# A change to a kernel

A Trainium2 kernel in Tile. Each change is traced through the code before it is run; then its result is given, and at the end why.

## The inputs

From the reference program:

~~~python
D_MODEL = 1024
BATCH = 1
SEQ = 256
DEPTH = 2
N_MIXERS = 2
N_MLSTM = (DEPTH + 1) // 2
N_HGRN = DEPTH // 2
CHUNK = 64
M_HEADS = 8
M_DV = D_MODEL // M_HEADS
M_DQK = M_DV // 2
M_QK = M_HEADS * M_DQK
M_V = M_HEADS * M_DV
M_PROJ = 2 * M_QK + 2 * M_V + 2 * M_HEADS
CONV_K = 4
IGATE_CAP = 15.0
HG_EXPAND = 128
HG_HEADS = D_MODEL // HG_EXPAND
HG_DK = HG_EXPAND
HG_DV = D_MODEL // HG_HEADS
HG_PROJ = 2 * HG_HEADS * HG_DK + 2 * D_MODEL
D_FF = 2816
N_EXPERTS = 8
TOP_K = 2
D_FF_EXPERT = D_FF // 2
EPS = 1e-6
NEG = -1e30
F_FLOOR = 1e-30
DEPTH_2 = 1
MEM_LEN = 256
MOBA_HEADS = 8
MOBA_HEAD_DIM = 64
MOBA_BLOCK = 256
MOBA_TOPK = 3
FOX_HEADS = 8
FOX_HEAD_DIM = 64
MEM_HEADS = 4
MEM_HEAD_DIM = 128
Q_BLOCK = 128
ROPE_THETA = 500000.0
ROPE_FRACTION_DIV = 4
N_BRANCHES = 3
D_FF_2 = ((-((-8 * D_MODEL) // 3)) + 255) // 256 * 256
NORM_EPS = 1e-6
MOBA_WIDTH = MOBA_HEADS * MOBA_HEAD_DIM
FOX_WIDTH = FOX_HEADS * FOX_HEAD_DIM
MEM_WIDTH = MEM_HEADS * MEM_HEAD_DIM
def setup_inputs(seed=0):
    out = dict(first_inputs(seed))
    for name, value in second_inputs(seed + 1).items():
        if name != "x":
            out[name + "_2"] = value
    return out
def setup_inputs(seed=0):
    import zlib
    import numpy as np
    out = dict(_drawn_inputs(seed))
    spreads = {}
    factors = {'norm1_w': 3.685,
     'norm2_w': 2.859,
     'm_i_bias': 8.0,
     'm_conv_b': 8.0,
     'm_norm_w': 6.537,
     'h_norm_w': 4.588,
     'g_q_moba_2': 4.199,
     'g_k_moba_2': 5.651,
     'g_q_fox_2': 4.697,
     'g_k_fox_2': 4.615,
     'g_q_mem_2': 8.0,
     'g_k_mem_2': 8.0,
     'g_mem_2': 5.847,
     'b_forget_2': 32.272}
    for name, (base, spread) in spreads.items():
        noise = np.random.default_rng([zlib.crc32(name.encode()), seed]).standard_normal(out[name].shape)
        drawn = base * np.exp(spread * noise) if base else spread * noise
        out[name] = jnp.asarray(drawn.astype(out[name].dtype))
    for name, factor in factors.items():
        out[name] = (out[name] * factor).astype(out[name].dtype)
    return out
~~~

## The kernel

This version passes the check below. Parts that the changes do not touch are left out, as marked.

~~~python
from collections import deque
from contextlib import ExitStack, contextmanager
from functools import partial
import numpy as np
import concourse.bacc as bacc
import concourse.bass as bass
import concourse.tile as tile
from concourse import mybir
from concourse.bass_utils import run_bass_kernel_spmd
F32 = mybir.dt.float32
F32R = mybir.dt.float32r
BF16 = mybir.dt.bfloat16
I32 = mybir.dt.int32
U32 = mybir.dt.uint32
AF = mybir.ActivationFunctionType
ALU = mybir.AluOpType
AX = mybir.AxisListType
P = 128
S = 256
D = 1024
DC = D // P
EPS = 1e-6
WHOLE = {0, 1, 2, 12}
FF = 2816
NE = 8
FFE = 1408
BIG = 1e30
TINY = 2.0 ** -60
def _cols(v):
    v = np.asarray(v).reshape(-1, P)
    return np.ascontiguousarray(v.T)
def _padcol(v):
    out = np.zeros((P, 1), np.float32)
    out[: v.shape[0], 0] = v
    return out
def _constants():
# ... lines 37 to 52 left out
    for n in range(7):
        L = 1 << n
# ... lines 55 to 76 left out
_CST, _CSTOFF = _constants()
def _vectors(i):
    parts = {
# ... lines 80 to 94 left out
        "gq_fox": _cols(np.tile(i["g_q_fox_2"][0], 2)),
        "gk_fox": _cols(np.tile(i["g_k_fox_2"][0], 2)),
# ... lines 97 to 106 left out
    return np.ascontiguousarray(np.concatenate(list(parts.values()), axis=1)), off
def _by_chunk(w):
    return np.ascontiguousarray(np.asarray(w).reshape(DC, P, -1).transpose(1, 0, 2).reshape(P, -1))
def _gate_weights(w):
    out = np.zeros((D, 40), np.float32)
    out[:, 0:8] = w[:, 3072:3080]
    out[:, 32:40] = w[:, 3080:3088]
    return _by_chunk(out)
def _transposed(x):
    return np.ascontiguousarray(np.asarray(x).reshape(S, DC, P).transpose(2, 1, 0).reshape(P, DC * S))
class Kernel:
    def __init__(self, ctx, tc, a, voff, out, tap=None):
# ... lines 119 to 121 left out
        pool = lambda name, **k: ctx.enter_context(tc.tile_pool(name=name, bufs=1, **k))
# ... lines 123 to 129 left out
        self.tiles, self.wide = 0, False
# ... lines 131 to 133 left out
    def t(self, pool, shape, tag, bufs=1, dt=F32):
        self.uid += 1
        return pool.tile(shape, dt, tag=tag, name=f"{tag}_{self.uid}", bufs=bufs)
    def bank(self, tag="ps"):
        return self.t(self.pp, [P, 512], tag, 4)
    def mm(self, out, l, r, start):
        self.last_mm = self.nc.tensor.matmul(out, l, r, start=start, stop=True, skip_group_check=True).ins
    def mm3(self, out, l, r, start):
        self.mm(out, l[0], r[0], start)
        if len(l) == 1:
            return
        self.mm(out, l[0], r[1], False)
        self.mm(out, l[1], r[0], False)
    def act(self, out, in_, f, **k):
        return self.nc.scalar.activation(out, in_, f, **k)
    def stt(self, out, in0, scalar, in1, op0, op1):
        return self.nc.vector.scalar_tensor_tensor(out, in0=in0, scalar=scalar, in1=in1, op0=op0, op1=op1)
    def tt(self, out, a, b, op):
        return self.nc.vector.tensor_tensor(out, a, b, op=op)
    def ts(self, out, a, s1, op0, s2=None, op1=None):
        if op1 is None:
            self.nc.vector.tensor_scalar(out, a, s1, None, op0=op0)
        else:
            self.nc.vector.tensor_scalar(out, a, s1, s2, op0=op0, op1=op1)
    def split(self, hi, lo, src):
        return self.act(hi, src, AF.Copy), self.tt(lo, src, hi.bitcast(F32), ALU.subtract)
    def raw(self, src, tag="raw"):
        t = self.t(self.wp, list(src.shape), tag, self.raws[tag])
        self.last_dma = self.nc.sync.dma_start(t, src).ins
        return t
    def tiles_t(self, w, c0, n=512, nk=DC):
        wv = w.rearrange("(k p) n -> p k n", p=P)
        return [wv[:, k0 : k0 + 4, c0 : c0 + n] for k0 in range(0, nk, 4)]
# ... lines 167 to 169 left out
        def ffn(wg, wu, wd, n):
            late = []
            for c0 in range(0, n, 512):
                m = min(512, n - c0)
                yield from t(wg, c0, m) + t(wu, c0, m) + late
                wv = wd.rearrange("(f p) n -> p f n", p=P)
                late = [wv[:, f : min(f + 2, (c0 + m) // P), :] for f in range(c0 // P, (c0 + m) // P, 2)]
            yield from late
        def columns(name, *starts):
            for c0 in starts:
                yield from t(a[name], c0)
# ... lines 181 to 195 left out
    def load(self):
        src = next(self.plan, None)
        if src is not None:
            self.tiles += 1
            self.loaded.append(self.raw(src, "raw2" if self.wide and self.tiles % 3 == 0 else "raw"))
        return src is not None
    def prepare(self, n):
        while len(self.ready) < n and (self.loaded or self.load()):
            self.ready.append(self.parts(self.loaded.popleft()))
    def weights(self, ahead=True):
        self.prepare(1)
        hl = self.ready.popleft()
        if ahead:
            self.prepare(self.depth)
        return hl
    @contextmanager
    def behind(self, *instructions):
        with ExitStack() as es:
            for ins in instructions:
                es.enter_context(self.tc.issue_after(ins))
            yield
    def parts(self, raw):
        self.taken += 1
        if self.taken - 1 in WHOLE:
            return (raw,)
        first = self.hold.pop() if self.hold else ()
        return self.parts_of(raw, first if isinstance(first, tuple) and first else (first, first))
    def parts_of(self, raw, behind):
        shape = list(raw.shape)
        hi = self.t(self.wp, shape, "whi", 3, F32R)
        lo = self.t(self.wp, shape, "wlo", 3, F32R)
        n = shape[1]
        step = max(1, n // 2)
        for k, first in zip(range(0, n, step), behind):
            with self.behind(*first):
                self.split(hi[:, k : k + step, :], lo[:, k : k + step, :], raw[:, k : k + step, :])
        return hi, lo
    def cst(self, name):
        g, o, n = _CSTOFF[name]
        return self.csts[g][:, o : o + n]
    def load_cst(self, pool, g):
        src = self.a[f"cst_{g}"]
        self.csts[g] = self.t(pool, list(src.shape), f"cst_{g}")
        self.nc.scalar.dma_start(self.csts[g], src)
    def vec(self, name, lo=0, n=None):
        o, w = self.voff[name]
        return self.vect[:, o + lo : o + lo + (n or w - lo)]
# ... lines 243 to 255 left out
    def like(self, hl, act, k):
        return [x[:, k, :] for x in act] if len(hl) == 2 else (self.full[:, k, :],)
    def proj_t(self, act, n=512, nk=DC, between=None, ends=None):
        nb = n // P
        banks = [self.bank("acc").rearrange("p (a s) -> p a s", a=2) for _ in range((nb + 1) // 2)]
# ... lines 261 to 263 left out
            def product(k, cb):
                return (
                    banks[cb // 2][:, cb % 2, :],
                    [x[:, k, cb * P : (cb + 1) * P] for x in hl],
                    self.like(hl, act, k0 + k),
                    k0 + k == 0 and cb % 2 == 0,
                )
# ... lines 271 to 280 left out
        return banks
    def proj_tok(self, act, between=None):
        banks = [self.bank("acc") for _ in range(2)]
        for k0 in (0, 4):
            hl = self.weights()
            for k in range(4):
                for tt in range(2):
                    self.mm3(
                        banks[tt],
                        [x[:, tt * P : (tt + 1) * P] for x in self.like(hl, act, k0 + k)],
                        [x[:, k, :] for x in hl],
                        k0 + k == 0,
                    )
                if between:
                    between(0.25)
        return banks
# ... lines 297 to 310 left out
    def mean_rsqrt(self, pool, sums, n, tag):
        v = self.t(pool, list(sums.shape), tag + "v", 2)
        self.ts(v, sums, 1.0 / n, ALU.mult, EPS, ALU.add)
        return self.rsqrt(pool, v, tag)
    def spread(self, out, col, start):
        self.mm(out, col.to_broadcast([P, P]), self.cst("ident"), start)
    def token_sums(self, out, sq, start, by=None):
        by = self.cst("ones")[:, 0:1] if by is None else by
        for tt in range(2):
            self.mm(out[:, tt, :], sq[:, tt * P : (tt + 1) * P], by, start and tt == 0)
    def stat_begin(self, tag="ps", second=None, together=6):
        self.second, self.together = second, together
        self.stbank = self.bank(tag)
        self.st = self.stbank[:, 0 : 2 if second is None else 4].rearrange("p (a b) -> p a b", a=2)
        self.stn = 0
    def stat_add(self, chunk, c=0):
        self.square(chunk, c)()
    def square(self, chunk, c=0):
        n, self.stn = self.stn, self.stn + 1
        together, by = (self.together, None) if self.second is None else (1, self.second[:, c, :])
        sq = self.t(self.tp, [P, S], "sq", 4)
        self.act(sq, chunk, AF.Square)
        if n < together:
            if n > 0:
                self.last_add = self.nc.gpsimd.tensor_tensor(sq, self.squares, sq, op=ALU.add).ins
            self.squares = sq
            if n < together - 1:
                return lambda: None
        return lambda: self.token_sums(self.st, sq, n == together - 1, by)
    def stat_end(self, busy=False):
        r = self.stat_tokens()
        if busy:
            self.idle_products(5)
        ps = self.stat_spread(r)
        if busy:
            with self.behind(self.last_mm):
                self.idle_products(3)
        return ps
    def idle_products(self, n):
        for _ in range(n):
            self.mm(self.stbank[:, S:], self.cst("ident"), self.x[:, 0, :], True)
    def stat_tokens(self):
        n = 1 if self.second is None else 2
        v = self.t(self.tp, [P, 2, n], f"st{n}v", 2)
        self.ts(v[:, :, 0], self.st[:, :, 0], 1.0 / D, ALU.mult, EPS, ALU.add)
        if n == 2:
            self.ts(v[:, :, 1], v[:, :, 0], EPS, ALU.mult)
            self.stt(v[:, :, 1], self.st[:, :, 1], 1.0 / D, v[:, :, 1], ALU.mult, ALU.add)
        return self.rsqrt(self.tp, v, f"st{n}")
    def stat_spread(self, r):
        n = r.shape[2]
        ps = self.bank()[:, : n * S].rearrange("p (a s) -> p a s", a=n)
        for i in reversed(range(n)):
            for tt in range(2):
                self.spread(ps[:, i, tt * P : (tt + 1) * P], r[:, tt, i : i + 1], i == n - 1 and tt == 0)
        return ps[:, 0, :] if n == 1 else ps
    def act_tiles(self):
        return [self.t(self.cp, [P, DC, S], "act_hi", 1, F32R), self.t(self.cp, [P, DC, S], "act_lo", 1, F32R)]
# ... lines 369 to 386 left out
    def scaled(self, x, g, tiles=None):
        hi, lo = tiles or self.act_tiles()
        for c in range(DC):
            self.act(hi[:, c, :], x[:, c, :], AF.Copy, scale=g[:, c : c + 1])
            last = self.stt(lo[:, c, :], x[:, c, :], g[:, c : c + 1], hi[:, c, :].bitcast(F32), ALU.mult, ALU.subtract)
        self.last_normed = [last.ins]
        self.hold = [] if tiles else [[last.ins]] * 3
        return hi, lo
    def held_factor(self, ps):
        r = self.t(self.rest, [P, S], "factor")
        self.act(r, ps, AF.Copy)
        return r
    def ada_tile(self, layer, j, tag="raw2"):
        w = self.t(self.wp, [P, 2, D], tag, self.raws[tag])
        self.nc.sync.dma_start(w, self.a["ada_w"][layer, 2 * j : 2 * j + 2].rearrange("c p k -> p c k"))
        o = layer * 48 + 2 * j
        with self.behind(*self.ada_behind):
            for i in range(2):
                last = self.nc.vector.scalar_tensor_tensor(
                    w[:, i, :], in0=w[:, i, :], scalar=1.0, in1=self.cond, op0=ALU.mult, op1=ALU.mult,
                    accum_out=self.mod[:, o + i : o + i + 1],
                )
            self.tt(self.mod[:, o : o + 2], self.mod[:, o : o + 2], self.vec("ada_b", o, 2), ALU.add)
        return last.ins
    def ada_until(self, n):
        while self.ada_now < n:
            self.ada_tile(self.ada_now // 24, self.ada_now % 24)
            self.ada_now += 1
    def ada_step(self, amount):
        self.ada_owed += amount
        while self.ada_owed >= 1:
            self.ada_owed -= 1
            self.ada_until(min(self.ada_now + 1, 48))
# ... lines 420 to 424 left out
        def normed(chunks):
            for c in chunks:
                t = self.t(self.tp, [P, S], "sq", 4)
                self.stt(t, x[:, c, :], g[:, c : c + 1], r, ALU.mult, ALU.mult)
                self.act(self.full[:, c, :], t, AF.Identity, bias=shift[:, c : c + 1])
        for j in range(4):
            self.ada_tile(0, j, "raw2" if j % 2 else "raw")
            last = self.ada_tile(0, 4 + j, "raw")
# ... lines 433 to 448 left out
    def mod_part(self, layer, i):
        o = layer * 48 + i * 8
        return self.mod[:, o : o + 8]
    def gain(self, layer, i, w):
        g = self.t(self.cp, [P, 8], f"gain{layer}{i}", 1)
        self.stt(g, self.mod_part(layer, i), 1.0, w, ALU.add, ALU.mult)
        return g
    def resid(self, ps, c, gate):
        chunk = self.x[:, c, :]
        if gate is None:
            resid = self.tt(chunk, ps, chunk, ALU.add)
        else:
            resid = self.stt(chunk, ps, gate[:, c : c + 1], chunk, ALU.mult, ALU.add)
        self.last_resid = resid.ins
        return self.square(chunk)
    def out_proj(self, act, gate, between=None, also=None):
        self.stat_begin()
        self.depth = 2
        def chunk(ps, c):
            sums = self.resid(ps, c, gate)
            def products():
                if also:
                    also(c)
                sums()
            return products
        for g in range(2):
            self.proj_t(act, between=between, ends=lambda banks, cb: chunk(banks[cb // 2][:, cb % 2, :], 4 * g + cb))
    def ffn(self, act, gate=None, between=None, factor=None):
# ... lines 477 to 484 left out
                def product(j, cb):
                    return (
                        down[0][cb // 2][:, cb % 2, :],
                        [x[:, j, cb * P : (cb + 1) * P] for x in hl],
                        hs[i + j],
                        first and i + j == 0 and cb % 2 == 0,
                    )
# ... lines 492 to 505 left out
        with self.tc.tile_pool(name="ffn", bufs=1) as pool:
# ... lines 507 to 549 left out
    def conditions(self, pool):
        self.cond = self.t(pool, [P, D], "cond")
        for half in range(2):
            ps = self.bank()
            for i in range(4):
                self.spread(ps[:, i * P : (i + 1) * P], self.vec("c", half * 4 + i, 1), i == 0)
            self.act(self.cond[:, half * 512 : (half + 1) * 512], ps, AF.Silu)
    def load_small(self, pool, name, plain=False):
        src = self.a[name]
        n = src.shape[1] // DC
        w = self.t(pool, [P, DC * n], name)
        self.nc.scalar.dma_start(w, src)
        if plain:
            return (w.rearrange("p (k n) -> p k n", k=DC),)
        hl = [self.t(pool, [P, DC, n], name + x, 1, F32R) for x in "hl"]
        with self.behind(*self.last_normed):
            self.split(*[x.rearrange("p k n -> p (k n)") for x in hl], w)
        return hl
    def small(self, out, hl, act):
        for k in range(DC):
            self.mm3(out, [x[:, k, :] for x in hl], self.like(hl, act, k), k == 0)
    def head_norm(self, pool, banks, heads, dst, scale, gain=None, by=None):
        nc = self.nc
        hd = 512 // heads
        ss = self.t(pool, [P, 2, heads], f"ss{heads}", 2)
        for tt in range(2):
            sq = self.t(self.tp, [P, 512], "sg", 2)
            square = self.act(sq, banks[tt], AF.Square, scale=1.0 if by is None else by[:, tt, :])
            total = nc.vector.tensor_reduce(ss[:, tt, :], sq.rearrange("p (h d) -> p h d", h=heads), axis=AX.X, op=ALU.add)
        self.last_squares = square.ins, total.ins
        r = self.mean_rsqrt(pool, ss, hd, f"r{heads}")
        if by is not None:
            self.tt(r, r, by.to_broadcast([P, 2, heads]), ALU.mult)
        for tt in range(2):
            y = self.t(self.tp, [P, 512], "h", 2)
            yv = y.rearrange("p (h d) -> p h d", h=heads)
            self.tt(yv, banks[tt].rearrange("p (h d) -> p h d", h=heads), r[:, tt, :].unsqueeze(2).to_broadcast([P, heads, hd]), ALU.mult)
            if gain is not None:
                self.tt(yv, yv, gain.unsqueeze(1).to_broadcast([P, heads, hd]), ALU.mult)
                tab = lambda n: self.cst(n)[:, tt * 8 : tt * 8 + 8].unsqueeze(1).to_broadcast([P, heads, 8])
                a, b, c, d = (self.t(pool, [P, heads, 8], n) for n in ("ra", "rb", "rc", "rd"))
                x1, x2 = yv[:, :, 0:8], yv[:, :, 8:16]
# ... lines 592 to 598 left out
            for c in range(4):
                nc.tensor.transpose(ps[:, c * P : (c + 1) * P], y[:, c * P : (c + 1) * P], self.cst("ident"))
            self.act(dst[:, :, tt * P : (tt + 1) * P], ps.rearrange("p (c t) -> p c t", c=4), AF.Copy, scale=scale)
    def run(self):
        nc, a, tc = self.nc, self.a, self.tc
# ... lines 604 to 606 left out
        with tc.tile_pool(name="cond", bufs=1) as pool:
# ... lines 608 to 612 left out
            with tc.tile_pool(name="mlstm", bufs=1) as mlstm:
# ... lines 614 to 630 left out
            with tc.tile_pool(name="hgrn", bufs=1) as hgrn:
                act = self.normed(x, self.stat_end(True), self.gain(1, 1, self.vec("n1", 8, 8)), self.mod_part(1, 0))
                act = self.hgrn(hgrn, act)
            self.ada_until(48)
        self.wide = False
        with tc.tile_pool(name="moe", bufs=1) as pool:
            kv = self.ctx.enter_context(tc.tile_pool(name="memkv", bufs=1, side="right"))
            self.mk = self.t(kv, [P, 4, S], "mk")
            self.mv = self.t(kv, [P, 2, 512], "mv")
            self.route_begin(pool)
            mem = self.memory_norm(pool)
            self.out_proj(act, self.mod_part(1, 2), also=self.route_add)
            self.tap("x3", x)
            self.moe(pool, mem)
        self.wide = False
        self.tap("x4", x)
        self.rest = self.ctx.enter_context(tc.tile_pool(name="rest", bufs=1, side="right"))
        g = self.t(self.rest, [P, 8], "gmix")
        self.tt(g, self.vec("final"), self.vec("g_mix"), ALU.mult)
        act = self.scaled(x, g)
        by = self.t(self.rest, [P, 2, 2], "by")
        nc.vector.tensor_copy(by, self.stat_tokens())
        self.attention(act, by)
        self.tap("x5", x)
        act = self.scaled(x, self.vec("g_ffn"))
        with self.behind(*self.last_normed):
            r = self.stat_tokens()
        down = self.ffn(act, factor=lambda: self.held_factor(self.stat_spread(r)))
        ov = self.out.rearrange("p (c s) -> p c s", c=DC)
        for b in range(4):
            self.tt(x[:, 2 * b : 2 * b + 2, :], down[b], x[:, 2 * b : 2 * b + 2, :], ALU.add)
            nc.sync.dma_start(ov[:, 2 * b : 2 * b + 2, :], x[:, 2 * b : 2 * b + 2, :])
    def memory_norm(self, pool):
        m = self.raw(self.a["memT"].rearrange("p (c s) -> p c s", c=DC))
        self.stat_begin()
        for c in range(DC):
            self.stat_add(m[:, c, :])
        tiles = [self.t(pool, [P, DC, S], n, 1, F32R) for n in ("yeh", "yel")]
        return self.scaled(m, self.vec("g_mem"), tiles), self.stat_tokens()
    def memory(self, pool, act, by):
        keys = self.proj_tok(act)
        products = self.last_mm
        self.head_norm(pool, keys, 4, self.mk, self.vec("gk_mem"), by=by)
        E = mybir.EngineType
        for engine, last in zip((E.PE, E.SP, E.Activation, E.DVE), (products, self.last_dma) + self.last_squares):
            with self.behind(last):
                self.tc.mark_branch_hint_location("overflow", "LikelyTaken", [engine])
        for tt, bank in enumerate(self.proj_tok(act)):
            self.act(self.mv[:, tt, :], bank, AF.Copy, scale=by[:, tt, :])
    def log_sigmoid(self, pool, f, tag):
        e = self.t(pool, [8, S], tag + "e")
        out = self.t(pool, [8, S], tag + "o")
        self.stt(e, f, -1.0, f, ALU.mult, ALU.max)
        self.act(e, e, AF.Exp, scale=-1.0)
        self.act(e, e, AF.Ln, bias=self.one[:8, 0:1])
        self.stt(out, f, 0.0, e, ALU.min, ALU.subtract)
        return out
    def two_rows(self, pool, rows, tag):
        both = self.t(pool, [P, S], tag, 1, F32R)
        self.nc.gpsimd.memset(both.bitcast(F32), 0.0)
        self.act(both[0:8, :], rows, AF.Copy)
        self.tt(both[32:40, :], rows, both[0:8, :].bitcast(F32), ALU.subtract)
        return both
    def row(self, out, both, h, start):
        self.mm(out, self.pick[:, h : h + 1].to_broadcast([P, P]), both, start)
    def running_sum(self, out, in_):
        n = in_.shape[0]
        self.nc.vector.tensor_tensor_scan(out, self.one[:n, :], in_, 0.0, op0=ALU.mult, op1=ALU.add)
    def mlstm(self, pool, act):
        nc, a = self.nc, self.a
        self.load_cst(pool, "mlstm")
        gate_w = self.load_small(pool, "gate_w", True)
        q = self.t(pool, [P, 4, S], "q")
        k = self.t(pool, [P, 4, S], "k")
        v = self.t(pool, [P, 2, D], "v")
        so = self.t(pool, [P, DC, S], "so")
        num = self.t(pool, [P, DC, S], "num")
        work = deque()
        def step(f):
            self.ada_step(f * 1.1)
            if work:
                work.popleft()()
        def convolved(g, dst):
            for b, bank in enumerate(self.proj_t(act, between=step if g else None)):
                for j in range(2):
                    cb = g * 4 + b * 2 + j
                    y = self.t(pool, [P, S], "conv", 2)
                    src = bank[:, j, :]
                    tap = lambda n: self.vec("conv_w", n * 8 + cb, 1)
                    self.act(y, src, AF.Identity, scale=tap(3), bias=self.vec("conv_b", cb, 1))
                    for n in range(3):
                        d = 3 - n
                        self.stt(y[:, d:], src[:, : S - d], tap(n), y[:, d:], ALU.mult, ALU.add)
                    self.act(dst[:, b * 2 + j, :], y, AF.Silu)
# ... lines 725 to 728 left out
        li, fp, bsum, u, mrun, floor = (row(n) for n in ("li", "fp", "bsum", "u", "mrun", "floor"))
        self.ts(li, gp[0:8, :S], self.vec("i_bias")[:8, :], ALU.add)
        nc.vector.tensor_copy(fp, gp[32:40, :S])
        self.ts(fp, fp, self.vec("f_bias")[:8, :], ALU.add)
        self.act(li, li, AF.Tanh, scale=1.0 / 15.0)
        lf = self.log_sigmoid(pool, fp, "lf")
        self.running_sum(bsum, lf)
        self.stt(u, li, 15.0, bsum, ALU.mult, ALU.subtract)
        nc.vector.tensor_tensor_scan(mrun, u, u, 0.0, op0=ALU.max, op1=ALU.max)
        self.tt(floor, bsum, mrun, ALU.add)
        self.act(floor, floor, AF.Exp, scale=-1.0)
        cols = self.t(pool, [P, 2, 2, 8], "cols")
        cps = self.bank()
        for n, src in enumerate((u, floor)):
            for sc in range(2):
                o = n * 16 + sc * 8
                nc.tensor.transpose(cps[:, o : o + 8], src[:, sc * P : (sc + 1) * P], self.cst("ident")[:8, :8])
        nc.vector.tensor_copy(cols.rearrange("p a b c -> p (a b c)"), cps[:, :32])
        low = self.cst("low")
        decay = []
        mrows = self.two_rows(pool, mrun, "mrows")
        def decay_of(h):
            pm = self.bank()
            self.row(pm[:, :S], mrows, h, True)
            e = self.t(pool, [P, 384], "e", 8)
            self.stt(e[:, 0:S], pm[:, :S], cols[:, 0, 0, h : h + 1], low, ALU.subtract, ALU.max)
            self.stt(e[:, S:384], pm[:, P:S], cols[:, 0, 1, h : h + 1], low[:, :P], ALU.subtract, ALU.max)
            self.act(e, e, AF.Exp, scale=-1.0)
            decay.append(e)
        work.extend(partial(decay_of, h) for h in range(8))
        convolved(1, k)
        probs = []
        def scores_of(c):
            pair = [(self.bank(), q[o : o + 64, c, :], k[o : o + 64, c, :]) for o in (0, 64)]
            for ps, qh, kh in pair:
                self.mm(ps[:, 0:S], kh[:, 0:P], qh, True)
            for ps, qh, kh in pair:
                self.mm(ps[:, S : S + P], kh[:, P:S], qh[:, P:S], False)
            for ps, qh, kh in pair:
                p = decay[len(probs)]
                self.stt(p, ps[:, :384], 0.125, p, ALU.mult, ALU.mult)
                probs.append(p)
        for c in range(4):
            work.extend(([lambda: None] * 3 if c == 0 else [lambda: None]) + [partial(scores_of, c)])
        for g in range(2):
            for tt, bank in enumerate(self.proj_tok(act, between=step)):
                self.act(v[:, tt, g * 512 : (g + 1) * 512], bank, AF.Copy)
        sums = self.bank()[:, :32].rearrange("p (n a h) -> p n a h", n=2, a=2)
        def values_of(h):
            p = probs[h]
            pn = self.bank()
            vh = v[:, :, h * P : (h + 1) * P]
            self.mm(pn[:, :S], vh[:, 0, :], p[:, :S], True)
            self.mm(pn[:, P:S], vh[:, 1, :], p[:, S:384], False)
            self.token_sums(sums[:, 0, :, h : h + 1], p[:, :S], h == 0)
            self.mm(sums[:, 0, 1, h : h + 1], p[:, S:384], self.cst("ones")[:, 0:1], False)
            sq = self.t(self.tp, [P, S], "sq", 4)
            self.act(sq, pn[:, :S], AF.Square)
            self.token_sums(sums[:, 1, :, h : h + 1], sq, False)
            self.last_num = self.act(num[:, h, :], pn[:, :S], AF.Copy, scale=self.vec("m_norm", h, 1)).ins
        work.extend(partial(values_of, h) for h in range(8))
        def gates(g):
            banks = self.proj_t(act, between=step)
            with self.tc.issue_after(self.last_num):
                for b, bank in enumerate(banks):
                    self.act(so[:, g * 4 + b * 2 : g * 4 + b * 2 + 2, :], bank, AF.Sigmoid)
# ... lines 795 to 815 left out
    def lower_bounds(self):
        self.lb, gam, inv, self.oml = (self.t(self.cp, [P, 8], n) for n in ("lb", "gam", "inv", "oml"))
        self.tt(gam, self.vec("lb"), self.vec("lb"), ALU.subtract)
        self.act(gam, gam, AF.Exp)
        self.nc.vector.reciprocal(inv, gam)
        self.tt(gam, gam, inv, ALU.mult)
        self.tt(self.lb, gam, gam, ALU.subtract)
        self.ts(self.oml, self.lb, -1.0, ALU.mult, 1.0, ALU.add)
    def hgrn(self, pool, act):
# ... lines 825 to 855 left out
        def queries(between=None):
            q = self.t(pool, [P, 4, S], "q", 2)
            for b, bank in enumerate(self.proj_t(act, between=between)):
                self.act(q[:, 2 * b : 2 * b + 2, :], bank, AF.Silu)
            return q
        def scores(q, k, bc, at, cr):
# ... lines 862 to 869 left out
            for n in range(8):
                L = 1 << n
# ... lines 872 to 928 left out
        def tiles():
            return self.t(pool, [P, 4, 2, P], "aT", 2), self.t(pool, [P, 4, P], "cross")
# ... lines 931 to 933 left out
        def step(amount):
            self.ada_step(amount)
            owed[0] += 2.25 * amount
            while owed[0] >= 1 and todo:
                owed[0] -= 1
                if next(todo[0], "end") == "end":
                    todo.popleft()
# ... lines 941 to 943 left out
        for g in range(2):
            for tt, bank in enumerate(self.proj_tok(act, between=step)):
                self.act(v[:, tt, g * 512 : (g + 1) * 512], bank, AF.Copy)
        hi, lo = self.act_tiles()
        y = outputs(0, *ac[0])
        for g in range(2):
            banks = self.proj_t(act, between=step)
            while todo:
                step(1)
            for b, bank in enumerate(banks):
                sl, to = slice(2 * b, 2 * b + 2), slice(4 * g + 2 * b, 4 * g + 2 * b + 2)
                sg = self.t(pool, [P, 2, S], "sgate", 2)
# ... lines 956 to 962 left out
    def route_begin(self, pool):
        nc = self.nc
        g, shift = self.gain(1, 4, self.vec("n2", 8, 8)), self.mod_part(1, 3)
        both = self.t(pool, [P, 4, 512], "late_w").rearrange("p a b -> p (a b)")
        self.gdiag = both[:, :D].rearrange("p (c n) -> p c n", c=DC)
        self.srow = both[:, D:]
        self.gw = self.t(self.cp, [P, DC, 8], "gw")
        nc.gpsimd.tensor_tensor(self.gw, self.router_w, g.unsqueeze(2).to_broadcast([P, DC, 8]), op=ALU.mult)
        for c in range(DC):
            nc.gpsimd.tensor_tensor(self.gdiag[:, c, :], self.cst("ident"), g[:, c : c + 1].to_broadcast([P, P]), op=ALU.mult)
        for half in range(2):
            ps = self.bank()
            for i in range(4):
                self.spread(ps[:, i * P : (i + 1) * P], shift[:, 4 * half + i : 4 * half + i + 1], i == 0)
            self.act(self.srow[:, half * 512 : half * 512 + 512], ps, AF.Copy)
        ps = self.bank()
        self.lgp = ps[:, :16].rearrange("p (a e) -> p a e", a=2)
        for c in range(DC):
            self.mm(ps[:, 16:24], shift[:, c : c + 1].to_broadcast([P, P]), self.router_w[:, c, :], c == 0)
        self.sw = self.t(self.cp, [P, 8], "sw")
        self.act(self.sw, ps[:, 16:24], AF.Copy)
    def route_add(self, c):
        for tt in range(2):
            self.mm(self.lgp[:, tt, :], self.x[:, c, tt * P : (tt + 1) * P], self.gw[:, c, :], False)
    def moe(self, pool, mem):
        nc, a, tc = self.nc, self.a, self.tc
        lg = self.t(pool, [P, 2, 8], "lg")
        xps = []
        for half in range(2):
            for tt in range(2):
                ps = self.bank("acc" if half else "ps")
                for c in range(4):
                    cc = half * 4 + c
# ... lines 996 to 998 left out
        for tt in range(2):
            self.stt(lg[:, tt, :], self.lgp[:, tt, :], r[:, tt, :], self.sw, ALU.mult, ALU.add)
        xt = [self.t(pool, [P, 2, D], n, 1, F32R) for n in ("xth", "xtl")]
        sm = lambda tag, shape=(P, 2, 8): self.t(pool, list(shape), tag)
        bcast = lambda x: x.unsqueeze(2).to_broadcast([P, 2, 8])
        desc = self.cst("desc").unsqueeze(1).to_broadcast([P, 2, 8])
        eq, oh1, oh2, l2 = (sm(n) for n in ("eq", "oh1", "oh2", "l2"))
        m1, m2, mx = (sm(n, (P, 2)) for n in ("m1", "m2", "mx"))
        def first_max(l, m, oh):
            nc.vector.tensor_reduce(m, l, axis=AX.X, op=ALU.max)
            self.tt(eq, l, bcast(m), ALU.is_ge)
            self.tt(eq, eq, desc, ALU.mult)
            nc.vector.tensor_reduce(mx, eq, axis=AX.X, op=ALU.max)
            self.tt(oh, eq, bcast(mx), ALU.is_equal)
        first_max(lg, m1, oh1)
        self.stt(l2, oh1, -3e38, lg, ALU.mult, ALU.add)
        first_max(l2, m2, oh2)
        mask, gate, pos, tmp = (sm(n) for n in ("mask", "gate", "pos", "tmp"))
        routed = self.tt(mask, oh1, oh2, ALU.add).ins
        pps = self.bank()
        self.mm(pps[:, 0:8], self.cst("before"), mask[:, 0, :], True)
        self.mm(pps[:, 8:16], self.cst("before"), mask[:, 1, :], False)
        self.mm(pps[:, 8:16], self.cst("ones"), mask[:, 0, :], False)
        self.mm(pps[:, 16:24], self.cst("ones"), mask[:, 0, :], False)
        self.mm(pps[:, 16:24], self.cst("ones"), mask[:, 1, :], False)
        nc.vector.tensor_copy(pos.rearrange("p a b -> p (a b)"), pps[:, :16])
        most = sm("most", (P, 1))
        mosti = self.t(pool, [P, 1], "mosti", 1, I32)
        nc.vector.tensor_reduce(most, pps[:, 16:24], axis=AX.X, op=ALU.max)
        nc.vector.tensor_copy(mosti, most)
        for n, ps in enumerate(xps):
            half, tt = n // 2, n % 2
            sl = slice(half * 512, half * 512 + 512)
            t = self.t(self.tp, [P, 512], "h", 2)
            self.stt(t, ps, r[:, tt, :], self.srow[:, sl], ALU.mult, ALU.add)
            self.split(xt[0][:, tt, sl], xt[1][:, tt, sl], t)
        e2, w1, w2 = (sm(n, (P, 2)) for n in ("e2", "w1", "w2"))
        self.tt(e2, m2, m1, ALU.subtract)
        self.act(e2, e2, AF.Exp)
        self.ts(w1, e2, 1.0, ALU.add)
        nc.vector.reciprocal(w1, w1)
        self.tt(w2, w1, e2, ALU.mult)
        self.tt(gate, oh1, bcast(w1), ALU.mult)
        self.tt(tmp, oh2, bcast(w2), ALU.mult)
        self.tt(gate, gate, tmp, ALU.add)
        self.wide = True
        self.hold = [[routed], []]
        self.memory(pool, *mem)
        self.depth = 1
        while len(self.loaded) < 2:
            self.load()
        over = nc.values_load(mosti[0:1, 0:1], min_val=0, max_val=S)
        self.hold = []
        with tc.If(over > P, label="overflow"):
            late = self.t(pool, [P, 2, 8], "late")
            self.ts(late, pos, float(P), ALU.subtract)
            self.experts(pool, xt, late, mask, gate, True)
        self.experts(pool, xt, pos, mask, gate, False)
    def experts(self, pool, xt, pos, mask, gate, late):
        nc, a = self.nc, self.a
        g2 = self.mod_part(1, 5)
        def load(src):
            if not late:
                return self.weights()
            w = self.t(pool, [P, 4, 512], "late_w")
            w = w.rearrange("p a b -> p (a b)")[:, : src.shape[1] * src.shape[2]].rearrange("p (a b) -> p a b", a=src.shape[1])
            nc.sync.dma_start(w, src)
            return (w,)
        def product(out, x, w, start):
            if not late:
                self.mm3(out, x, w, start)
            else:
                self.mm(out, x[0].bitcast(F32), w[0], start)
                self.mm(out, x[1].bitcast(F32), w[0], False)
        for pr in range(NE // 2):
            disp = self.t(pool, [P, 2, 2, P], "disp", 2, F32R)
            for i in range(2):
                e = 2 * pr + i
                for tt in range(2):
                    self.ts(disp[:, tt, i, :], self.cst("iota"), pos[:, tt, e : e + 1], ALU.is_equal, mask[:, tt, e : e + 1], ALU.mult)
            xe = self.act_tiles()
            for c in range(DC):
                ps = self.bank()
                for n in range(2):
                    for tt in range(2):
                        self.mm(ps[:, n * S : (n + 1) * S], xt[n][:, tt, c * P : (c + 1) * P], disp[:, tt, :, :].rearrange("p e s -> p (e s)"), n + tt == 0)
                self.act(xe[0][:, c, :], ps[:, :S], AF.Copy)
                self.act(xe[1][:, c, :], ps[:, S:], AF.Copy)
            gps = self.bank()
            gslot = self.t(pool, [P, 2], "gslot", 2)
            for i in range(2):
                e = 2 * pr + i
                for tt in range(2):
                    self.mm(gps[:, i : i + 1], disp[:, tt, i, :].bitcast(F32), gate[:, tt, e : e + 1], i + tt == 0)
            nc.vector.tensor_copy(gslot, gps[:, :2])
            back = self.t(pool, [P, 2, S], "back", 1, F32R)
            bps = self.bank()
            for i in range(2):
                for tt in range(2):
                    self.mm(bps[:, i * S + tt * P : i * S + (tt + 1) * P], disp[:, tt, i, :], self.identr, i + tt == 0)
            self.act(back.rearrange("p a s -> p (a s)"), bps, AF.Copy)
            ye = [self.t(pool, [P, 2, D], n, 1, F32R) for n in ("yeh", "yel")]
            for i in range(2):
                e = 2 * pr + i
                wg = a["moe_w_gate"][e].rearrange("(k p) n -> p k n", p=P)
                wu = a["moe_w_up"][e].rearrange("(k p) n -> p k n", p=P)
                wd = a["moe_w_down"][e].rearrange("(f p) n -> p f n", p=P)
                yb = []
                def turned(h, n):
                    hps = self.bank()
                    for f in range(n // P):
                        nc.tensor.transpose(hps[:, f * P : (f + 1) * P], h[:, f * P : (f + 1) * P], self.cst("ident"))
                    ht = [self.t(pool, [P, 512], m, 2, F32R) for m in ("hth", "htl")]
                    self.split(ht[0][:, :n], ht[1][:, :n], hps[:, :n])
                    return ht
                def down(ht, c0, n):
                    nf = n // P
                    if not yb:
                        yb.extend([self.bank(), self.bank()])
                    for f0 in range(0, nf, 2):
                        m = min(2, nf - f0)
                        fc = c0 // P + f0
                        hl = load(wd[:, fc : fc + m, :])
                        for f in range(m):
                            sl = slice((f0 + f) * P, (f0 + f + 1) * P)
                            for half in range(2):
                                product(yb[half], [x[:, sl] for x in ht], [x[:, f, half * 512 : half * 512 + 512] for x in hl], fc + f == 0)
                pend = None
                for c0 in range(0, FFE, 512):
                    n = min(512, FFE - c0)
                    bk = []
                    for wv in (wg, wu):
                        ps = self.bank("acc")
                        for k0 in (0, 4):
                            hl = load(wv[:, k0 : k0 + 4, c0 : c0 + n])
                            for k in range(4):
                                product(ps[:, :n], [x[:, k0 + k, i * P : (i + 1) * P] for x in xe], [x[:, k, :] for x in hl], k0 + k == 0)
                        bk.append(ps)
                        if wv is wg and pend is not None:
                            pend = (turned(pend[0], pend[2]),) + pend[1:]
                    sg = self.t(self.tp, [P, 512], "sg", 2)
                    h = self.t(self.tp, [P, 512], "h", 2)
                    self.act(sg[:, :n], bk[0][:, :n], AF.Silu)
                    self.tt(h[:, :n], sg[:, :n], bk[1][:, :n], ALU.mult)
                    if c0 + n == FFE:
                        h = turned(h, n)
                    if pend is not None:
                        down(*pend)
                    pend = (h, c0, n)
                down(*pend)
                for half in range(2):
                    hs = slice(half * 512, half * 512 + 512)
                    self.act(ye[0][:, i, hs], yb[half], AF.Copy, scale=gslot[:, i : i + 1])
                    self.stt(ye[1][:, i, hs], yb[half], gslot[:, i : i + 1], ye[0][:, i, hs].bitcast(F32), ALU.mult, ALU.subtract)
            last = not late and pr == NE // 2 - 1
            if last:
                second = self.t(self.cp, [P, DC, 2], "second")
                nc.vector.tensor_copy(second[:, :, 0], self.one[:, :DC])
                self.tt(second[:, :, 1], self.vec("final"), self.vec("final"), ALU.mult)
                self.stat_begin("acc", second)
            for c2 in range(4):
                ps = self.bank()
                for j in range(2):
                    c = 2 * c2 + j
                    for i in range(2):
                        for n in range(2):
                            self.mm(ps[:, j * S : (j + 1) * S], ye[n][:, i, c * P : (c + 1) * P], back[:, i, :], i + n + j == 0)
                    self.stt(self.x[:, c, :], ps[:, j * S : (j + 1) * S], g2[:, c : c + 1], self.x[:, c, :], ALU.mult, ALU.add)
                    if last:
                        self.stat_add(self.x[:, c, :], c)
    def causal_heads(self, pool, q, k, v, y, bias):
        nc = self.nc
        queries = (slice(0, P), slice(P, 384))
        for c in range(4):
# ... lines 1173 to 1175 left out
            for ps, qh, kh in pair:
                self.mm(ps[:, P:384], qh[:, P:S], kh, False)
            if bias is not None:
                for i, (ps, qh, kh) in enumerate(pair):
                    self.row(ps[:, 0:P], bias[:, 0:P], 2 * c + i, False)
                    self.row(ps[:, P:384], bias, 2 * c + i, False)
            for ps, qh, kh in pair:
                self.mm(ps[:, 0:P], self.identb, self.upb, False)
                self.mm(ps[:, S:384], self.identb, self.upb, False)
            probs = []
            for ps, qh, kh in pair:
                nm, sm = (self.t(pool, [P, 2], n, 2) for n in ("nm", "sm"))
                e = self.t(pool, [P, 384], "e", 2)
                for j, sl in enumerate(queries):
                    nc.vector.tensor_reduce(nm[:, j : j + 1], ps[:, sl], axis=AX.X, op=ALU.max, negate=True)
                    last = self.act(e[:, sl], ps[:, sl], AF.Exp, bias=nm[:, j : j + 1], accum_out=sm[:, j : j + 1])
                nc.vector.reciprocal(sm, sm)
                for j, sl in enumerate(queries):
                    self.ts(e[:, sl], e[:, sl], sm[:, j : j + 1], ALU.mult)
                pt = self.bank()
                for j in range(3):
                    nc.tensor.transpose(pt[:, j * P : (j + 1) * P], e[:, j * P : (j + 1) * P], self.cst("ident"))
                p = self.t(pool, [P, 384], "p", 2)
                nc.vector.tensor_copy(p, pt[:, :384])
                probs.append(p)
            po = self.bank()
            heads = [(po[i * 64 : i * 64 + 64], v[:, :, (2 * c + i) * 64 : (2 * c + i + 1) * 64], p) for i, p in enumerate(probs)]
            for out, vh, p in heads:
                self.mm(out[:, :S], vh[:, 0, :], p[:, :S], True)
            for out, vh, p in heads:
                self.mm(out[:, P:S], vh[:, 1, :], p[:, S:384], False)
            self.split(y[0][:, c, :], y[1][:, c, :], po[:, :S])
        return last
    def attention(self, act, both):
        nc, a = self.nc, self.a
        with ExitStack() as es:
            pool = es.enter_context(self.tc.tile_pool(name="attn", bufs=1))
            self.load_cst(pool, "attn")
            self.identb = self.t(pool, [P, P], "identb", 1, BF16)
            nc.vector.tensor_copy(self.identb, self.cst("ident"))
            self.upb = self.t(pool, [P, P], "upb", 1, BF16)
            nc.vector.tensor_copy(self.upb, self.cst("up"))
            merged = self.t(pool, [P, DC, S], "merged")
            flat = lambda x: x.rearrange("p a s -> p (a s)")
            by = both[:, :, 1:2]
            def qk(heads, tag, scale, gain=None, banks=None):
                out = self.t(pool, [P, 4, S], tag, 2)
                self.head_norm(pool, banks or self.proj_tok(act), heads, out, scale, gain, by)
                return out
            def scaled(gain, scale):
                g = self.t(pool, [P, 1], "scaled" + gain)
                self.ts(g, self.vec(gain), scale, ALU.mult)
                return g
            def values():
                v = self.t(self.wp, [P, 2, 512], "raw2", self.raws["raw2"])
                for tt, bank in enumerate(self.proj_tok(act)):
                    self.act(v[:, tt, :], bank, AF.Copy, scale=by[:, tt, :])
                return v
            def gates(last):
                sa = self.t(pool, [P, DC, S], "sa")
                for g in range(2):
                    for b, bank in enumerate(self.proj_t(act)):
                        c = g * 4 + 2 * b
                        self.tt(sa[:, c : c + 2, :], bank, r.unsqueeze(1).to_broadcast([P, 2, S]), ALU.mult)
                with self.tc.issue_after(last.ins):
                    for c in range(0, DC, 2):
                        self.act(sa[:, c : c + 2, :], sa[:, c : c + 2, :], AF.Sigmoid)
                return sa
# ... lines 1244 to 1257 left out
            def outputs():
                return [self.t(pool, [P, 4, S], n, 1, F32R) for n in ("yh", "yl")]
# ... lines 1260 to 1314 left out
_WEIGHTS = (
# ... lines 1316 to 1319 left out
def arrays_of(inputs):
    i = {k: np.asarray(v) for k, v in inputs.items()}
    vecs, voff = _vectors(i)
    arrays = {"vecs": vecs, "xT": _transposed(i["x"][0]), "memT": _transposed(i["mem_2"][0])}
    arrays["gate_w"] = _gate_weights(i["m_w_in"][0])
    arrays["router_w"] = _by_chunk(i["moe_router"][0])
    arrays["forget_w"] = _by_chunk(i["w_in_2"][0][:, 3072:3080])
    arrays.update(_CST)
    arrays["ada_w"] = np.ascontiguousarray(i["ada_w"].transpose(0, 2, 1).reshape(2, 6 * DC, P, D))
    for n in _WEIGHTS:
        arrays[n] = np.ascontiguousarray(i[n][0])
    return arrays, voff
def kernel(**inputs):
    arrays, voff = arrays_of(inputs)
    nc = bacc.Bacc("TRN2", target_bir_lowering=False, num_devices=1)
    aps = {}
    for n, v in arrays.items():
        aps[n] = nc.dram_tensor(f"in_{n}_dram", v.shape, mybir.dt.from_np(v.dtype), kind="ExternalInput").ap()
    out = nc.dram_tensor("out_0_dram", (P, DC * S), F32, kind="ExternalOutput").ap()
    with tile.TileContext(nc) as tc, ExitStack() as ctx:
        Kernel(ctx, tc, aps, voff, out).run()
    r = run_bass_kernel_spmd(nc, [{f"in_{n}_dram": v for n, v in arrays.items()}], core_ids=[0])
    o = np.asarray(r.results[0]["out_0_dram"]).reshape(P, DC, S)
    return np.ascontiguousarray(o.transpose(2, 1, 0).reshape(1, S, D))
~~~

## The check

Each version is built for the chip and then run in the instruction-level simulator with its race detector on. The run must end, and the outputs must be finite and agree with the reference within bounds. A version can fail by a data race, a semaphore race, a deadlock, NaN or inf, wrong values, a read of memory that it has not written, or a refusal by the build. The simulator fills memory that was never written with NaN and refuses most reads of bytes that still belong to an earlier tile. Tile gives a tile its slot at its first write; tiles of one tag take their slots in the order in which the code first writes them, while other ready work may be reordered; a deadlock over slots is found when the kernel is built.

## Change 1, to the kernel above

~~~diff
--- before.py
+++ after.py
@@ -675,8 +675,11 @@
         for engine, last in zip((E.PE, E.SP, E.Activation, E.DVE), (products, self.last_dma) + self.last_squares):
             with self.behind(last):
                 self.tc.mark_branch_hint_location("overflow", "LikelyTaken", [engine])
-        for tt, bank in enumerate(self.proj_tok(act)):
-            self.act(self.mv[:, tt, :], bank, AF.Copy, scale=by[:, tt, :])
+        banks = self.proj_tok(act)
+        def values():
+            for tt, bank in enumerate(banks):
+                self.act(self.mv[:, tt, :], bank, AF.Copy, scale=by[:, tt, :])
+        return values
     def log_sigmoid(self, pool, f, tag):
         e = self.t(pool, [8, S], tag + "e")
         out = self.t(pool, [8, S], tag + "o")
@@ -1043,7 +1046,8 @@
         self.tt(gate, gate, tmp, ALU.add)
         self.wide = True
         self.hold = [[routed], []]
-        self.memory(pool, *mem)
+        disp = self.dispatch(pool, pos, mask, 0)
+        values = self.memory(pool, *mem)
         self.depth = 1
         while len(self.loaded) < 2:
             self.load()
@@ -1053,8 +1057,16 @@
             late = self.t(pool, [P, 2, 8], "late")
             self.ts(late, pos, float(P), ALU.subtract)
             self.experts(pool, xt, late, mask, gate, True)
-        self.experts(pool, xt, pos, mask, gate, False)
-    def experts(self, pool, xt, pos, mask, gate, late):
+        values()
+        self.experts(pool, xt, pos, mask, gate, False, disp)
+    def dispatch(self, pool, pos, mask, pr):
+        disp = self.t(pool, [P, 2, 2, P], "disp", 2, F32R)
+        for i in range(2):
+            e = 2 * pr + i
+            for tt in range(2):
+                self.ts(disp[:, tt, i, :], self.cst("iota"), pos[:, tt, e : e + 1], ALU.is_equal, mask[:, tt, e : e + 1], ALU.mult)
+        return disp
+    def experts(self, pool, xt, pos, mask, gate, late, disp=None):
         nc, a = self.nc, self.a
         g2 = self.mod_part(1, 5)
         def load(src):
@@ -1070,12 +1082,10 @@
             else:
                 self.mm(out, x[0].bitcast(F32), w[0], start)
                 self.mm(out, x[1].bitcast(F32), w[0], False)
+        both = [self.bank("acc") for _ in range(2)] if late else None
         for pr in range(NE // 2):
-            disp = self.t(pool, [P, 2, 2, P], "disp", 2, F32R)
-            for i in range(2):
-                e = 2 * pr + i
-                for tt in range(2):
-                    self.ts(disp[:, tt, i, :], self.cst("iota"), pos[:, tt, e : e + 1], ALU.is_equal, mask[:, tt, e : e + 1], ALU.mult)
+            if pr or disp is None:
+                disp = self.dispatch(pool, pos, mask, pr)
             xe = self.act_tiles()
             for c in range(DC):
                 ps = self.bank()
@@ -1128,7 +1138,7 @@
                     n = min(512, FFE - c0)
                     bk = []
                     for wv in (wg, wu):
-                        ps = self.bank("acc")
+                        ps = both[len(bk)] if late else self.bank("acc")
                         for k0 in (0, 4):
                             hl = load(wv[:, k0 : k0 + 4, c0 : c0 + n])
                             for k in range(4):
~~~

### Trace

1. The hunks in order.
 - `memory`: the second `proj_tok(act)` still runs there. The two copies into `self.mv` move into a returned closure, so two "acc" PSUM banks and `by` live longer.
 - `moe`: `disp = self.dispatch(pool, pos, mask, 0)` is issued before `memory`, and `values` keeps the closure.
 - After the `If`: `values()` runs, then `experts(..., False, disp)`.
 - `dispatch`: the old four `self.ts` writes, tag "disp", `bufs` 2, shape [128, 2, 2, 128] F32R.
 - `experts`: two "acc" tiles `both` are made when `late`. The "disp" tile is made only when `pr or disp is None`. The gate/up bank is `both[len(bk)]` when `late`.

2. Operands of the early `dispatch`. It reads `self.cst("iota")`, `pos[:, tt, e : e + 1]` and `mask[...]`. `pos` is written by `nc.vector.tensor_copy(pos..., pps[:, :16])` and `mask` by `self.tt(mask, oh1, oh2, ALU.add)`. Both come earlier in `moe`, and neither is rewritten: the late path writes a separate tile `late`. The four writes cover `tt` 0..1 and `i` 0..1, so every byte of the tile is filled. All operands are in SBUF on VectorE, the same instruction as before. For `pr` = 0, `e` is 0 and 1, as in the old loop.

3. "acc" slots by hand. `bank` gives "acc" 4 slots. `keys = self.proj_tok(act)` takes two and the second `proj_tok` takes the other two. The two "acc" banks of `xps` were last read by the `self.stt(t, ps, ...)` loop, before `memory`. `head_norm` on `keys` reads its banks before the branch. At the `If`, slots held: 2 (values). Slots free once `head_norm` has read: 2 (keys). `both` takes exactly those two at its first products. No other "acc" tile is written in the late call, since `stat_begin("acc", second)` needs `not late`. Demand peaks at 4 of 4.

4. Are the `both` banks safe to reuse for every column block? Late trips are `c0` = 0, 512, 1024 with `n` = 512, 512, 384, for 8 experts. On each trip `bk` starts empty, so the gate uses `both[0]` and, after `bk.append(ps)`, the up product uses `both[1]`. The first `product` has `k0 + k == 0`, so `start` is true and the bank's written-bits are cleared. PSUM data from the previous trip is therefore overwritten, in line with what the Trainium skill's PSUM page says of `first_mm`. At `c0` = 1024 both the writes and the reads are `[:, :n]` with `n` = 384, so no stale column is read. The next gate product must follow the earlier `self.act(sg[:, :n], bk[0][:, :n], AF.Silu)`, and the next up product the `self.tt(h...)`. These are write-after-read pairs on one tile, which Tile orders with semaphores. Each of the two is a full bank, so the gate and up groups do not share written-bits.

5. "disp" slots by hand. `bufs` is 2. The outer tile takes one slot and keeps it until the last `bps` product of `pr` = 0 in the final `experts` call. Late `pr` = 0: `disp is None` is true, so `dispatch` takes the second slot. `pr` = 1: a third tile is wanted while the outer one is still held. Is this a deadlock? The late `pr` = 0 tile is last read by its `xe`, `gps` and `bps` products. None of these waits on `pr` = 1, so its slot comes free and `pr` = 1 takes it. `pr` = 2 and 3 repeat this; only overlap is lost.

6. That rests on a free slot being taken, not on strict rotation. If slots rotated, late `pr` = 1 would land on the outer tile, whose readers come after the `If`, and nothing could move. Tile allocates from a free pool, and the passing code needs that too. In `mlstm`, `sums = self.bank()` holds one of 4 "ps" slots while `values_of` writes eight `pn` banks and then adds to `sums`. Strict rotation would bring the fifth `pn` onto `sums`. In the late path itself `yb` holds two "ps" banks while `turned` keeps asking for `hps`. The rotation suspicion is therefore refuted by printed lines.

7. Final call, "disp". In `pr` = 0, `if pr or disp is None` is false, so the outer tile is used. In `pr` = 1 the name is rebound to a new tile; the second slot was released inside the branch. `pr` = 2 can take the outer tile's slot once `pr` = 0's products are done. Skipping the branch leaves the outer tile untouched, and taking it leaves it untouched as well, since step 5 never reuses its slot.

8. Late reads by `values()`. It reads `banks`, written before the branch and held through it, and `by`, the `stat_tokens()` result from `memory_norm`. Could another statistics tile take the slot of `by`? The one other factor in sight, `r`, is last read in the `xps` loop before `memory`. No `stat_tokens` lies between `memory` and `values()`. The lines of `rsqrt` and 996–998 are left out, but neither lies in the moved interval. `late` and the expert tiles use other tags.

9. `self.mv` is now first written after the `If`. Its tile is in "memkv", whose pool was entered on `self.ctx` and outlives `moe`. The printed lines between hold no reader of `mv`; its consumer is in the attention code (left out), called after `moe` returns. `values()` runs on both paths, outside the branch, so every byte is written.

10. `mem`'s activation tiles use tags "yeh" and "yel" with one buffer, and late experts write `ye` under those tags. Both `proj_tok(act)` calls remain in `memory`, so the reads of these tiles still precede the branch; only the bank evacuation moved. The same holds for `act_tiles()`, which is untouched here.

11. Neighbours on each engine. The removed ScalarE copies carried the bank read and the release of two "acc" slots; step 3 accounts for that release. After the `If`, the first gate and up banks can use the two slots left by `both` (or by `keys`), and `values()` frees the other two without depending on any expert. The hint loop still uses `self.last_squares` from `head_norm`, and `products` is still captured after the key projection. `self.hold` is popped by the same number of `weights()` calls, since `dispatch` calls none. On VectorE the four new early `ts` wait only on `pos` and `mask`.

12. Space: no new tag, shape or buffer count appears; PSUM tags remain "ps" 4 and "acc" 4.

13. Weighing: no fault is found on a certain or possible schedule. The riskiest new access is the late `dispatch` with the outer `disp` held over the branch. It is closed by the remaining slot of `bufs` 2 and by free-slot allocation, which `sums` and `pn` already require. The forecast is that the version runs to the end with unchanged numbers; residual doubt lies in tiles held across the branch.

Verdict before the run: it passes the check (chance of passing: 82 in 100).

### Result

The version deadlocked.

~~~text
DeadlockException: Deadlock detected!
Tile disp_728_5651 (needed by I-5646, BassTileConditionalBlock from kernel.py::1056) is waiting for a slot of tag 'disp' of pool 'moe' (bufs=2); only 1 of that tag's slots is held (by disp_692_5441), but this control-flow block can't start until as many are free as its body uses.
Tile raw_1140_8150 (needed by I-8151, InstDMACopy from kernel.py::162) is waiting for a slot of tag 'raw' of pool 'weights' (bufs=4); all of that tag's slots are held by raw_1114_8029, raw_1123_8074, raw_1130_8104, raw_724_5630.
Tile whi_1112_8011 (needed by I-8013, InstActivation from kernel.py::148) is waiting for a slot of tag 'whi' of pool 'weights' (bufs=3); all of that tag's slots are held by whi_1109_7992, whi_718_5566, whi_721_5598.
Tile raw2_1147_8191 (needed by I-8192, InstDMACopy from kernel.py::162) is waiting for a slot of tag 'raw2' of pool 'weights' (bufs=2); all of that tag's slots are held by raw2_1120_8054, raw2_1133_8124.
If the tiles on a line above must be live at the same time, raise bufs= for their tag or give some of them another tag.
  line 1349, in kernel: with tile.TileContext(nc) as tc, ExitStack() as ctx:
~~~

## Trying a fix

Step 5 of the trace found the shortage over "disp" but wrongly let the late tiles share one remaining slot. The message says that the block needing disp_728_5651 cannot start until as many slots are free as its body uses. The late call writes four "disp" tiles over `bufs` 2, so its body likely uses both slots, while disp_692_5441, the tile from the early `dispatch`, holds one until the `experts` call after the block. The block waits for that call and the call waits for the block. The "raw", "whi" and "raw2" lines name later weight tiles queued behind it. The early `dispatch` set it off. One repair is to keep the late tiles off the tag held across the block. Raising `bufs` costs space and may raise the body's use too. Tag "hth" has two slots of the same 2048 bytes per partition, idle at the branch.

~~~diff
--- before.py
+++ after.py
@@ -1060,6 +1060,6 @@
         values()
         self.experts(pool, xt, pos, mask, gate, False, disp)
-    def dispatch(self, pool, pos, mask, pr):
-        disp = self.t(pool, [P, 2, 2, P], "disp", 2, F32R)
+    def dispatch(self, pool, pos, mask, pr, tag="disp"):
+        disp = self.t(pool, [P, 2, 2, P], tag, 2, F32R)
         for i in range(2):
             e = 2 * pr + i
@@ -1086,5 +1086,5 @@
         for pr in range(NE // 2):
             if pr or disp is None:
-                disp = self.dispatch(pool, pos, mask, pr)
+                disp = self.dispatch(pool, pos, mask, pr, "hth" if late else "disp")
             xe = self.act_tiles()
             for c in range(DC):
~~~

The block then writes no "disp" tile, and both "hth" slots are free before it, so no slot is held across it on either tag. No space is added. The new risk lies inside the block: at `c0` = 1024 two `ht` tiles are live, but the `xe`, `gps` and `bps` products that read the late tile come earlier and depend on neither. The "acc" count, 2 held and 2 used, remains the main doubt. Chance of passing: 84 in 100.

The patched version passed the check.

The build now orders the branch and the check passes, which bears out the shortage of "disp" slots; the patched version was not run on a chip. The patch cures the fault and keeps the early `dispatch`. "no slot is held across it on either tag" is false: the early tile still holds one "disp" slot, harmless since the block writes none. Late `dispatch` tiles now share the two "hth" slots with `ht[0]`.

## Why change 1 failed

A Tile `If` is scheduled as one unit, and by the message it starts only when as many slots of a tag are free as its body uses. A slot that only code after the block releases therefore cannot count. In the passing kernel every "disp" tile was made inside `experts` and last read there, so none was live across the branch.

On a chip. The build stops while the instructions are being ordered, so no program exists and nothing reaches a chip.

The trace in hindsight. Step 5 went wrong at "so its slot comes free and `pr` = 1 takes it": it handed out slots one at a time inside the block. A Tile `If` schedules everything inside as a discrete unit, so four body tiles, `bufs` 2 and one outside holder should have raised the question of what must be free on entry. The exact entry condition appears only in the message.

Step 6 tested rotation instead, with `sums` and `yb`; neither is held across the branch, so neither says anything of its entry. Step 7's reason, "since step 5 never reuses its slot", rests on step 5, and step 13 inherits the error while naming the right tile as the riskiest. Step 3 holds for "acc": two slots held and two used by `both` fit the four, and the patched version passes with that count.

To carry over. When a tile is moved to be live across a Tile `If`, count for its tag the slots held outside by tiles that the body does not use plus all the slots the body uses, against `bufs`, because the block starts only when the slots that its body still needs are free together.
